# A change to a kernel

A Trainium2 kernel in Tile for eight cores. Each change is traced through the code before it is run; then its result is given, and at the end why.

## The inputs

From the reference program:

~~~python
D_MODEL = 1024
BATCH = 1
SEQ = 256
DEPTH = 2
PLE_DIM = 256
FOX_HEADS = 8
FOX_HEAD_DIM = 64
FOX_WIDTH = FOX_HEADS * FOX_HEAD_DIM
Q_BLOCK = 128
POOL_WINDOWS = (2, 4, 8, 16)
POOL_GROUPS = 4
POOL_GROUP_DIM = 128
POOL_WIDTH = POOL_GROUPS * POOL_GROUP_DIM
GDN_HEADS = 4
GDN_HEAD_DIM = 128
GDN_WIDTH = GDN_HEADS * GDN_HEAD_DIM
GDN_CONV = 4
GDN_CHUNK = 64
N_BRANCHES = 3
IN_SPLITS = (3 * FOX_WIDTH, FOX_HEADS, POOL_WIDTH, 3 * GDN_WIDTH, GDN_HEADS, GDN_HEADS, GDN_WIDTH, N_BRANCHES * D_MODEL)
IN_WIDTH = sum(IN_SPLITS)
PEER_HEADS = 8
PEER_KEYS = 128
PEER_N_EXPERTS = PEER_KEYS * PEER_KEYS
PEER_QUERY_DIM = 256
PEER_HALF = PEER_QUERY_DIM // 2
PEER_TOPK = 16
PEER_TOKEN_BLOCK = 128
DEEPNORM_ALPHA = (2 * DEPTH) ** 0.25
DEEPNORM_BETA = (8 * DEPTH) ** -0.25
LN_EPS = 1e-5
RMS_EPS = 1e-6
L2_EPS = 1e-6
kernel_name = "hybrid_fox_pool_gdn_peer_deepnorm"
~~~

The reference program's inputs, by name, type and shape, before any split over the cores:

~~~text
x: bfloat16 [1, 256, 1024]
p: bfloat16 [2, 1, 256, 256]
w_in: bfloat16 [2, 1024, 7184]
fox_fb: bfloat16 [2, 8]
pool_w: bfloat16 [2, 4, 128, 128]
pool_scale: bfloat16 [2, 512]
gdn_conv: bfloat16 [2, 4, 1, 1536]
gdn_a_log: bfloat16 [2, 4]
gdn_dt_bias: bfloat16 [2, 4]
gdn_norm: bfloat16 [2, 128]
w_branch: bfloat16 [2, 3, 512, 1024]
w_out: bfloat16 [2, 1024, 1024]
ln1_g: bfloat16 [2, 1024]
ln1_b: bfloat16 [2, 1024]
peer_wq: bfloat16 [2, 1024, 2048]
peer_k1: bfloat16 [2, 8, 128, 128]
peer_k2: bfloat16 [2, 8, 128, 128]
peer_u: bfloat16 [2, 16384, 1024]
peer_v: bfloat16 [2, 16384, 1024]
ple_gate: bfloat16 [2, 1024, 1024]
ple_proj: bfloat16 [2, 256, 1024]
ln2_g: bfloat16 [2, 1024]
ln2_b: bfloat16 [2, 1024]
~~~

## The kernel

This version passes the check below. Parts that the changes do not touch are left out, as marked.

~~~python
from contextlib import ExitStack
import ml_dtypes
import numpy as np
import concourse.bass as bass
from concourse import mybir
BF = mybir.dt.bfloat16
F32 = mybir.dt.float32
U32 = mybir.dt.uint32
A = mybir.AluOpType
AF = mybir.ActivationFunctionType
AXX = mybir.AxisListType.X
ALL = ("core_a", "core_b", "hbm")
PAIR = ("core_a", "core_b")
GROUPS = [list(range(8))]
NL = 2
ALPHA = 4 ** 0.25
NEG = -1e30
def input_shard_spec():
    return {
        "fox_fb": (None, ALL),
        "pool_w": (None, PAIR, None, "hbm"),
        "pool_scale": (None, ALL),
# ... lines 23 to 42 left out
    mats = [
        (p == f) * 1.0,
        np.where(f <= p, 0.0, NEG),
        np.where(f >= p, 0.0, NEG),
        (p <= f) * 1.0,
    ]
    for lev in range(7):
# ... lines 50 to 52 left out
    mats = np.stack(mats, axis=1)
# ... lines 54 to 66 left out
def kernel(tc, ins, outs):
    nc = tc.nc
    V, S, G, T, SP = nc.vector, nc.scalar, nc.gpsimd, nc.tensor, nc.sync
    out = outs[0]
    mats_d, band_d, icnt_d = const_tables()
    mats_d = nc.inline_tensor(mats_d, name="c_mats")
    band_d = nc.inline_tensor(band_d, name="c_band")
    icnt_d = nc.inline_tensor(icnt_d, name="c_icnt")
    with ExitStack() as es:
        cst = es.enter_context(tc.sbuf_pool(name="cst", bufs=1))
        wp = es.enter_context(tc.sbuf_pool(name="wp", bufs=1))
        up = es.enter_context(tc.sbuf_pool(name="up", bufs=16))
        vp = es.enter_context(tc.sbuf_pool(name="vp", bufs=10))
        sp_ = es.enter_context(tc.sbuf_pool(name="stg", bufs=6))
        ap_ = es.enter_context(tc.sbuf_pool(name="act", bufs=1))
        psum = {
            "g": es.enter_context(tc.psum_pool(name="pg", bufs=4)),
            "p": es.enter_context(tc.psum_pool(name="pp", bufs=2)),
            "t": es.enter_context(tc.psum_pool(name="pt", bufs=2)),
        }
        def sb(shape, dt, name, pool=None, **k):
            return (pool or ap_).tile(shape, dt, name=name, tag=k.pop("tag", name), **k)
        def ps(shape, dt=F32, tag="p"):
            return psum[tag].tile(shape, dt, name="ps_" + tag, tag=tag)
        def exchange(dst, src, **pat):
            with tc.collective(replica_groups=GROUPS, shared_outs=[dst], sems=1) as cc:
                (recv,) = cc.sems
                inc = cc.remote_dma_broadcast_einops(dst, src, remote_sem=recv, **pat)
                cc.wait_inc(recv, inc, acquire=[dst])
        bulk = []
        gate = []
        def load(dst, src, pace=4):
            ins_ = SP.dma_start(out=dst, in_=src)
            ins_ = getattr(ins_, "ins", ins_)
            info = mybir.DependencyInfo(mybir.DependencyClass.Sync, mybir.DependencyReason.DATA)
            if gate:
                tc.add_manual_dep(ins_, gate[-1].name, info, reason="start of a bulk load")
            if len(bulk) >= pace:
                tc.add_manual_dep(ins_, bulk[-pace].name, info, reason="pace of bulk loads")
            bulk.append(ins_)
        junk = sb([128, 1], F32, "junk", cst)
        zero1 = sb([128, 1], F32, "zero1", cst)
        V.memset(zero1[:], 0.0)
        def preload(func):
            S.activation(junk[:], zero1[:], func)
        def warm(n):
            p = ps([128, 512], tag="t")
            for _ in range(n):
                T.matmul(p[:], lhsT=wz[:, 0:128], rhs=wz[:], start=True, stop=True)
        AG = dict(repeat="R p f -> S p R f")
# ... lines 117 to 122 left out
        mats = sb([128, 11, 128], BF, "mats", cst)
        S.dma_start(out=mats[:, 0:4, :], in_=mats_d[:, 0:4, :])
        ident, fmask, dmask, tri = (mats[:, i, :] for i in range(4))
# ... lines 126 to 131 left out
        def load_w_in(l):
            def cols(dst, c0, n):
                load(dst, w_in[l, :, bass.ds(c0, n)].rearrange("(k p) c -> p k c", p=128), 2 if l else 6)
            wfba = sb([128, 8, 3], BF, f"wfba{l}", wp)
            wg = sb([128, 8, 448], BF, f"wg{l}", wp, tag="wg")
            wf = sb([128, 8, 192], BF, f"wf{l}", wp, tag="wf")
            wpl = sb([128, 8, 128], BF, f"wpl{l}", wp, tag="wpl")
            wgt = sb([128, 8, 384], BF, f"wgt{l}", wp, tag="wgt")
            cols(wfba[:, :, 2:3], h + 3596, 1)
            cols(wfba[:, :, 1:2], h + 3592, 1)
            cols(wfba[:, :, 0:1], pid + 1536, 1)
            cols(wg[:, :, 0:128], h * 128 + 2568, 128)
            if l == 0:
                cv = ins["gdn_conv"]
                def cvrow(dst, c0, n):
                    SP.dma_start(out=dst, in_=cv[:, :, 0, bass.ds(c0, n)].rearrange("l j c -> (l j) c"))
                cvrow(prow[0:8, :], h * 128 + 512, 128)
                cvrow(prow[8:16, :], h * 128, 128)
                cvrow(prow[16:24, 0:64], pid * 64 + 1024, 64)
                cvrow(prow[16:24, 64:128], h * 128 - (pid % 2) * 64 + 1088, 64)
                for i, n in enumerate(("fox_fb", "gdn_a_log", "gdn_dt_bias")):
                    S.dma_start(out=prs[:, i, :], in_=ins[n][:, 0:1].rearrange("l o -> o l").partition_broadcast(128))
            cols(wg[:, :, 128:256], h * 128 + 2056, 128)
            cols(wg[:, :, 256:320], pid * 64 + 3080, 64)
            cols(wg[:, :, 320:384], h * 256 - pid * 64 + 3144, 64)
            if l == 0:
                S.dma_start(out=mats[:, 4:11, :], in_=mats_d[:, 4:11, :])
                for i, n in enumerate(("ln1_g", "ln1_b", "ln2_g", "ln2_b")):
                    SP.dma_start(out=prowb[2 * i : 2 * i + 2, :], in_=ins[n][:, :])
                SP.dma_start(out=prowb[8:10, 0:64], in_=ins["gdn_norm"][:, :])
                SP.dma_start(out=prowb[10:12, 64:128], in_=ins["pool_scale"][:, :])
            for i in range(3):
                cols(wf[:, :, i * 64 : i * 64 + 64], pid * 64 + 512 * i, 64)
            cols(wg[:, :, 384:448], pid * 64 + 3600, 64)
            cols(wpl[:], h * 128 + 1544, 128)
            for i in range(3):
                cols(wgt[:, :, i * 128 : i * 128 + 128], pid * 128 + 4112 + 1024 * i, 128)
            return wfba, wg, wf, wpl, wgt
        w0 = load_w_in(0)
        xo = sb([128, 2, 128], BF, "xo")
        SP.dma_start(out=xo[:], in_=ins["x"][0, :, bass.ds(pid * 128, 128)].rearrange("(b p) c -> p b c", p=128))
        band = sb([128, 2, 256], BF, "band", cst)
        SP.dma_start(out=band[:], in_=band_d[bass.ds((pid // 2) * 256, 256), :].rearrange("(b p) c -> p b c", p=128))
        icnt = sb([128, 256], F32, "icnt", cst)
        SP.dma_start(out=icnt[64:128, :], in_=icnt_d[bass.ds((pid // 2) * 64, 64), :])
# ... lines 177 to 183 left out
        identf = sb([128, 128], F32, "identf", cst)
        V.tensor_copy(identf[:], ident)
        nhalf = sb([128, 2], F32, "nhalf", cst)
        G.memset(nhalf[:], -0.5)
        phalf = sb([128, 2], F32, "phalf", cst)
        G.memset(phalf[:], 0.5)
        hT = sb([128, 8, 256], BF, "hT", tag="hT0")
        for i in range(2):
            p = ps([128, 4, 2, 128], BF, "t")
            for k in range(4):
                for b in range(2):
                    T.transpose(p[:, k, b, :], xn[:, b, (4 * i + k) * 128 : (4 * i + k + 1) * 128], ident)
            (S.copy if i else V.tensor_copy)(hT[:, 4 * i : 4 * i + 4, :], p[:].rearrange("p k b c -> p k (b c)"))
        psc = sb([128, NL, 3], F32, "psc", cst)
        V.tensor_copy(psc[:], prs[:].rearrange("p i l -> p l i"))
        nfb = sb([128, NL], F32, "nfb", cst)
        V.tensor_scalar(nfb[:], psc[:, :, 0], -1.0, None, op0=A.mult)
        nea = sb([128, NL], F32, "nea", cst)
        S.activation(nea[:], psc[:, :, 1], AF.Exp)
        V.tensor_scalar(nea[:], nea[:], -1.0, None, op0=A.mult)
        prm = sb([128, 24], F32, "prm", cst)
        pprm = ps([128, 24], BF, "g")
        T.transpose(pprm[:], prow[:], ident[0:24, 0:24])
        V.tensor_copy(prm[:], pprm[:])
        def make_diag(l, eng):
            dg = sb([128, 12, 128], BF, "dg")
            eng.tensor_tensor(
                dg[:].rearrange("p (c j) f -> p c j f", c=3),
                ident.unsqueeze(1).unsqueeze(1).to_broadcast([128, 3, 4, 128]),
                prm[:].rearrange("p (c l j) -> p l c j", c=3, l=2)[:, l].unsqueeze(3).to_broadcast([128, 3, 4, 128]),
                op=A.mult,
            )
            return dg
# ... lines 217 to 223 left out
        def late_setup():
            pprm = ps([128, 12], BF, "t")
            T.transpose(pprm[:], prowb[:], ident[0:12, 0:12])
            V.tensor_copy(prmb[:], pprm[:])
            V.tensor_scalar(zn[:], prmb[:, 8:10], 0.5, None, op0=A.mult)
            V.tensor_scalar(ah[:], xo[:], ALPHA, None, op0=A.mult)
        def load_rest_a(l):
            w = {}
            w["wbA"] = sb([128, 8, 128], BF, f"wbA{l}", wp, tag="wbA")
            w["wbB"] = sb([64, 8, 128], BF, f"wbB{l}", wp, tag="wbB")
            wb = ins["w_branch"]
            for n in range(3):
                dst = w["wbB"][:] if n == 2 else w["wbA"][n * 64 : n * 64 + 64]
                load(dst, wb[l, n].rearrange("(r p) c -> p r c", p=64))
            w["wpw"] = sb([128, 64], BF, f"wpw{l}", wp, tag="wpw")
            load(w["wpw"][:], ins["pool_w"][l, 0])
            w["kk"] = sb([128, 2, 128], BF, f"kk{l}", wp, tag="kk")
            load(w["kk"][:, 0], ins["peer_k1"][l, 0])
            load(w["kk"][:, 1], ins["peer_k2"][l, 0])
            w["plp"] = sb([128, 2, 128], BF, f"plp{l}", wp, tag="plp")
            load(w["plp"][:], ins["ple_proj"][l].rearrange("(k p) c -> p k c", p=128))
            w["pin"] = sb([128, 2, 256], BF, f"pin{l}", wp, tag="pin")
            load(w["pin"][:], ins["p"][l, 0].rearrange("(b p) c -> p b c", p=128))
            w["wo"] = sb([128, 8, 128], BF, f"wo{l}", wp, tag="wo")
            load(w["wo"][:], ins["w_out"][l].rearrange("(k p) c -> p k c", p=128))
            return w
        def load_rest_b(l, w):
            w["wq"] = sb([128, 8, 256], BF, f"wq{l}", wp, tag="wq")
            load(w["wq"][:], ins["peer_wq"][l].rearrange("(k p) c -> p k c", p=128))
            w["plg"] = sb([128, 8, 128], BF, f"plg{l}", wp, tag="plg")
            load(w["plg"][:], ins["ple_gate"][l].rearrange("(k p) c -> p k c", p=128))
            return w
        def load_u(l):
            us = []
            for j in range(16):
                u = sb([128, 1024], BF, f"u{l}_{j}", sp_, tag="ustg")
                load(u[:], ins["peer_u"][l, j * 128 : (j + 1) * 128, :])
                us.append(u)
            return us
        def load_v(l):
            vs = []
            for j in range(16):
                v = sb([128, 1024], BF, f"v{l}_{j}", *((sp_,) if j < 6 else (vp,)), tag="ustg" if j < 6 else "v")
                load(v[:], ins["peer_v"][l, j * 128 : (j + 1) * 128, :])
                vs.append(v)
            return vs
        def small(name, n=2, dt=F32):
            return sb([128, n], dt, name)
        def mixer(l, hT, ah, wts, dg, rest):
            wfba, wg, wf, wpl, wgt = wts
            L = {"rest": rest, "us": us0}
            def proj(dst, w, c0, n, ks=range(8)):
                for k in ks:
                    T.matmul(dst, lhsT=w[:, k, c0 : c0 + n], rhs=hT[:, k, :], start=k == 0, stop=k == 7)
            def blk(b):
                return slice(b * 128, b * 128 + 128)
            def fill_gen():
# ... lines 281 to 364 left out
                for n in range(3):
# ... lines 366 to 378 left out
                    pg = ps([128, 256])
                    proj(pg[:], wgt, n * 128, 128, range(4))
                    yield
                    proj(pg[:], wgt, n * 128, 128, range(4, 8))
                    S.activation(thg[:, n, :], pg[:], AF.Tanh, scale=0.5)
                    yield
                L["uts"] = []
                for j in range(16):
                    if j == 3:
                        pg = prep_peer(l, L["rest"], L)
                        next(pg, None)
                        yield
                    if j == 5:
# ... lines 392 to 399 left out
            fg = fill_gen()
            def fill(n):
                for _ in range(n):
                    if next(fg, "end") == "end":
                        break
# ... lines 405 to 409 left out
            thg = sb([128, 3, 256], F32, "thg")
            xp = sb([128, 3, 260], BF, "xp")
            G.memset(xp[:, :, 0:3], 0.0)
            pf = ps([128, 2, 3], tag="g")
            for b in range(2):
                for k in range(8):
                    T.matmul(pf[:, b, :], lhsT=hT[:, k, blk(b)], rhs=wfba[:, k, :], start=k == 0, stop=k == 7)
            X = sb([128, 2, 2], F32, "spx")
            V.tensor_scalar(X[:, 1, :], pf[:, :, 2], psc[:, l, 2:3], None, op0=A.add)
            V.tensor_scalar(X[:, 0, :], pf[:, :, 0], -1.0, nfb[:, l : l + 1], op0=A.mult, op1=A.add)
            Xa = sb([128, 2, 2], F32, "spa")
            V.scalar_tensor_tensor(Xa[:], X[:], -1.0, X[:], op0=A.mult, op1=A.max)
            S.activation(Xa[:], Xa[:], AF.Exp, scale=-1.0)
            eb = small("eb")
            S.activation(eb[:], pf[:, :, 1], AF.Exp, scale=-1.0)
            S.activation(Xa[:], Xa[:], AF.Ln, bias=1.0)
            preload(AF.Tanh)
            spv = sb([128, 2, 2], F32, "spv")
            V.scalar_tensor_tensor(spv[:], X[:], 0.0, Xa[:], op0=A.max, op1=A.add)
            gsf = sb([128, 2, 2], F32, "gsf")
            V.tensor_scalar(gsf[:, 1, :], spv[:, 1, :], nea[:, l : l + 1], None, op0=A.mult)
            V.tensor_scalar(gsf[:, 0, :], spv[:, 0, :], 8.0, None, op0=A.mult)
            ghl = sb([128, 2, 2, 2], BF, "ghl")
            V.tensor_copy(ghl[:, 0], gsf[:])
            V.tensor_tensor(ghl[:, 1], gsf[:], ghl[:, 0], op=A.subtract)
            def gcol(dst, kind, mat, b, start=False, stop=False):
                for i in range(2):
                    T.matmul(dst, lhsT=ghl[:, i, kind, b : b + 1].to_broadcast([128, 128]), rhs=mat, start=start and i == 0, stop=stop and i == 1)
            beta = small("beta")
            V.tensor_scalar(beta[:], eb[:], 1.0, None, op0=A.add)
            V.reciprocal(beta[:], beta[:])
            kq = sb([128, 2, 256], BF, "kq")
            for i in range(2):
                pk = ps([128, 256], tag="g")
                proj(pk[:], wg, 128 * i, 128)
                xc = (S.copy if i else V.tensor_copy)(xp[:, i, 3:259], pk[:])
            if l:
                gate.append(getattr(xc, "ins", xc))
                L["us"] = load_u(l)
                load_rest_b(l, L["rest"])
            def conv(i):
                pc = ps([128, 256], tag="g")
                for j in range(4):
                    T.matmul(pc[:], lhsT=dg[:, 4 * i + j, :], rhs=xp[:, i, j : j + 256], start=j == 0, stop=j == 3)
                th = sb([128, 256], F32, f"thk{i}")
                S.activation(th[:], pc[:], AF.Tanh, scale=0.5)
                V.scalar_tensor_tensor(kq[:, i, :], th[:], 1.0, pc[:], op0=A.add, op1=A.mult)
# ... lines 457 to 471 left out
            dec = sb([128, 3, 128], F32, "dec")
# ... lines 473 to 486 left out
            ss = small("ss")
            V.reciprocal(ss[:], sk[:])
            V.tensor_tensor(ss[:], ss[:], beta[:], op=A.mult)
            hs = small("hs")
            G.tensor_tensor(hs[:], sk[:], phalf[:], op=A.pow)
            G.tensor_scalar(hs[:], hs[:], 0.5, None, op0=A.mult)
            fill(2)
            Lp = sb([128, 3, 128], BF, "Lp")
            V.scalar_tensor_tensor(Lp[:, 0:2, :], pKK[:, 0:2, :], ss[:, 0:1], dec[:, 0:2, :], op0=A.mult, op1=A.mult)
            V.scalar_tensor_tensor(Lp[:, 2, :], pKK[:, 2, :], ss[:, 1:2], dec[:, 2, :], op0=A.mult, op1=A.mult)
            BT = sb([128, 7, 2, 128], BF, "BT", tag="d4")
            Ld = Lp[:, 0:3:2, :]
            for lev in range(7):
                (V if lev < 2 else G).tensor_tensor(BT[:, lev], Ld, mats[:, 4 + lev, :].unsqueeze(1).to_broadcast([128, 2, 128]), op=A.mult)
            X2 = [sb([128, 2, 128], BF, f"Tx{b}", tag=f"Tx{b}0") for b in range(2)]
            for b in range(2):
                V.tensor_tensor(X2[b][:, 1], ident, BT[:, 0, b, :], op=A.subtract)
            for b in range(2):
                pB = ps([128, 128], tag="g")
                T.matmul(pB[:], lhsT=BT[:, 0, b, :], rhs=ident, start=True, stop=True)
                V.tensor_tensor(X2[b][:, 0], ident, pB[:], op=A.subtract)
            G.tensor_tensor(kqs[:, 1], kq[:, 1], kq[:, 1], op=A.mult)
            fill(1)
            pKQ = ps([128, 3, 128])
            T.matmul(pKQ[:, 0:2, :].rearrange("p a b -> p (a b)"), lhsT=kq[:, 0, blk(0)], rhs=kq[:, 1, :], start=True, stop=True)
            T.matmul(pKQ[:, 2, :], lhsT=kq[:, 0, blk(1)], rhs=kq[:, 1, blk(1)], start=True, stop=True)
            Ap = sb([128, 3, 128], BF, "Ap")
            V.scalar_tensor_tensor(Ap[:, 0:2, :], pKQ[:, 0:2, :], ss[:, 0:1], dec[:, 0:2, :], op0=A.mult, op1=A.mult)
            V.scalar_tensor_tensor(Ap[:, 2, :], pKQ[:, 2, :], ss[:, 1:2], dec[:, 2, :], op0=A.mult, op1=A.mult)
            for lev in range(1, 7):
                P1s = []
                for b in range(2):
                    p1 = ps([128, 128], tag="g")
                    T.matmul(p1[:], lhsT=BT[:, lev, b, :], rhs=X2[b][:, 0, :], start=True, stop=True)
                    P1 = sb([128, 128], BF, f"P1{b}")
                    S.copy(P1[:], p1[:])
                    P1s.append(P1)
                fill(1)
                for b in range(2):
                    P1 = P1s[b]
                    p2 = ps([128, 2, 128], tag="g")
                    Xn = sb([128, 2, 128], BF, f"Tx{b}", tag=f"Tx{b}{lev % 2}")
                    T.matmul(p2[:, 1, :], lhsT=P1[:], rhs=X2[b][:, 1, :], start=True, stop=True)
                    if lev < 6:
                        T.matmul(p2[:, 0, :], lhsT=X2[b][:, 1, :], rhs=P1[:], start=True, stop=True)
                        V.tensor_tensor(Xn[:], X2[b][:], p2[:], op=A.subtract)
                    else:
                        V.tensor_tensor(Xn[:, 1], X2[b][:, 1], p2[:, 1], op=A.subtract)
                    X2[b] = Xn
                fill(1)
            wv = sb([128, 2, 128], BF, "wv")
            pw = ps([128, 128], tag="g")
            T.matmul(pw[:], lhsT=X2[0][:, 1, :], rhs=r[:, 0, :], start=True, stop=True)
            V.tensor_copy(wv[:, 0, :], pw[:])
            psq = ps([128, 2], tag="g")
            for b in range(2):
                T.matmul(psq[:, b : b + 1], lhsT=kqs[:, 1, blk(b)], rhs=onesb[:], start=True, stop=True)
            cq = small("cq")
            V.tensor_scalar(cq[:], psq[:], 4e-6, 1.28e-4, op0=A.add, op1=A.mult)
# ... lines 546 to 548 left out
            T.matmul(pm[:], lhsT=Lp[:, 1, :], rhs=wv[:, 0, :], start=True, stop=True)
            r2 = sb([128, 128], BF, "r2")
            V.tensor_tensor(r2[:], r[:, 1, :], pm[:], op=A.subtract)
            T.matmul(po[:, 0, :], lhsT=Ap[:, 0, :], rhs=wv[:, 0, :], start=True, stop=True)
            fill(1)
            pw1 = ps([128, 128], tag="g")
            T.matmul(pw1[:], lhsT=X2[1][:, 1, :], rhs=r2[:], start=True, stop=True)
            S.copy(wv[:, 1, :], pw1[:])
            T.matmul(po[:, 1, :], lhsT=Ap[:, 1, :], rhs=wv[:, 0, :], start=True, stop=False)
            fill(1)
            T.matmul(po[:, 1, :], lhsT=Ap[:, 2, :], rhs=wv[:, 1, :], start=False, stop=True)
            so = small("so")
            osq = sb([128, 2, 128], BF, "osq")
# ... lines 562 to 566 left out
            on = sb([128, 2, 64], BF, "on")
# ... lines 568 to 579 left out
            def branch(w, a, lo, hi):
                p = ps([128, 256], tag="g")
                for R in range(8):
                    T.matmul(p[:], lhsT=w[lo:hi, R, :], rhs=a[lo:hi, R, :], start=R == 0, stop=R == 7)
                return p
            m0 = sb([128, 256], F32, "m0")
            m1 = sb([128, 256], F32, "m1")
            p = branch(rest["wbA"], L["ag1"], 0, 64)
            V.scalar_tensor_tensor(m0[:], thg[:, 0, :], 1.0, p[:], op0=A.add, op1=A.mult)
            p = branch(rest["wbA"], L["ag1"], 64, 128)
            V.scalar_tensor_tensor(m1[:], thg[:, 1, :], 1.0, p[:], op0=A.add, op1=A.mult)
            V.tensor_tensor(m0[:], m0[:], m1[:], op=A.add)
            fill(1)
            p = branch(rest["wbB"], ag2, 0, 64)
            m2 = sb([128, 256], F32, "m2", tag="thv")
            V.scalar_tensor_tensor(m2[:], thg[:, 2, :], 1.0, p[:], op0=A.add, op1=A.mult)
            mg = sb([128, 256], BF, "mg")
            V.tensor_tensor(mg[:], m0[:], m2[:], op=A.add)
            mT = sb([128, 8, 256], BF, "mT", tag="b4")
            exchange(mT[:], mg[:], **AG)
# ... lines 600 to 627 left out
        def ln_rows(l, which, n):
            return [lnf[:, l, 2 * which + i, :].unsqueeze(1).to_broadcast([128, n, 128]) for i in range(2)]
        def ln_T(l, which, xh, n):
            p = [ps([128, 128], tag="g") for _ in range(n)]
            for i in range(n):
                T.transpose(p[i][:], xh[:, i, :], identf[:])
            c = which * 4 + l
            return p, prmb[:, c : c + 1], prmb[:, c + 2 : c + 3]
        def ln1(l, y, fill):
            xh = ln_core(l, 0, y, (0, 1), lambda: fill(6))
            hi = sb([128, 256], BF, "ho")
# ... lines 639 to 646 left out
            hT = sb([128, 8, 256], BF, "hT", tag="hT1")
            hL = sb([128, 8, 256], BF, "hL", tag="a4")
            with tc.collective(replica_groups=GROUPS, shared_outs=[hT[:], hL[:]], sems=2) as cc:
                r1, r2 = cc.sems
                i1 = cc.remote_dma_broadcast_einops(hT[:], hi[:], remote_sem=r1, **AG)
                i2 = cc.remote_dma_broadcast_einops(hL[:], lo[:], remote_sem=r2, **AG)
                cc.wait_inc(r1, i1, acquire=[hT[:]])
                cc.wait_inc(r2, i2, acquire=[hL[:]])
            fill(30)
            if l == 0:
# ... lines 657 to 664 left out
        def ln2_block(l, y, b, last, hT, ah):
# ... lines 666 to 677 left out
            p, g, bb = ln_T(l, 1, xh, 1)
            ho = sb([128, 128], BF, f"ho2{b}")
            S.activation(ho[:], p[0][:], AF.Identity, scale=g, bias=bb)
            exchange(hT[:, :, b * 128 : b * 128 + 128], ho[:], **AG)
            G.tensor_tensor(ah[:, b, :], xh[:, 0], lnf[:, l, 2, :], op=A.mult)
            G.tensor_tensor(ah[:, b, :], ah[:, b, :], lnf[:, l, 3, :], op=A.add)
        def prep_peer(l, rest, L):
            kT = sb([128, 2, 128], BF, "kT")
            p = ps([128, 2, 128], BF)
# ... lines 687 to 703 left out
        def peer(l, hT, hL, ah, L):
# ... lines 705 to 708 left out
            def act(j0, j1):
                for jp in range(j0, j1):
                    p = ps([128, 2, 256])
                    for jj in range(2):
                        for k in range(8):
                            T.matmul(p[:, jj, :], lhsT=uts[2 * jp + jj][:, k, :], rhs=hT[:, k, :], start=k == 0, stop=k == 7)
                    S.activation(gact[:, 2 * jp : 2 * jp + 2, :], p[:], AF.Gelu)
            pq = ps([128, 2, 256])
            for i in range(2):
                for k in range(16):
                    T.matmul(pq[:, i, :], lhsT=rest["wq"][:, k % 8, i * 128 : i * 128 + 128], rhs=(hL if k // 8 else hT)[:, k % 8, :], start=k == 0, stop=k == 15)
            qT = sb([128, 2, 256], BF, "qT", tag="kq")
            gate.append(getattr(qc := S.copy(qT[:], pq[:]), "ins", qc))
            vs = load_v(l)
            nxt = None
            if l < NL - 1:
                nxt = (load_w_in(l + 1), make_diag(l + 1, G), load_rest_a(l + 1))
            act(0, 1)
            qL = sb([128, 2, 256], BF, "qL", tag="m0")
            V.tensor_tensor(qL[:], pq[:], qT[:], op=A.subtract)
            psc_ = [ps([128, 2, 128], tag="g") for _ in range(2)]
            for b in range(2):
                for i in range(2):
                    T.matmul(psc_[b][:, i, :], lhsT=qT[:, i, b * 128 : b * 128 + 128], rhs=kT[:, i, :], start=True, stop=False)
                    T.matmul(psc_[b][:, i, :], lhsT=qL[:, i, b * 128 : b * 128 + 128], rhs=kT[:, i, :], start=False, stop=True)
            d3s = {}
            def topk(b):
# ... lines 736 to 746 left out
                cand = sb([128, 16, 16], F32, f"cand{b}", tag=("dec", "pr")[b])
# ... lines 748 to 760 left out
                xr = sb([128, 2, 16, 16], BF, f"xr{b}", tag=("xr", "m0")[b])
# ... lines 762 to 773 left out
                yield
                V.max_index(pos[:, 8:16], tv[:, 8:16], ctmp[:])
                yield
                ntm = small(f"ntm{b}", 1)
                V.tensor_scalar(ntm[:], tv[:, 0:1], -1.0, None, op0=A.mult)
                yield
                wt = sb([128, 16], F32, f"wt{b}")
                wsum = small(f"wsum{b}", 1)
                G.tensor_scalar(ntm[:], ntm[:], 0.5, None, op0=A.mult)
                th = sb([128, 16], F32, f"wth{b}")
                S.activation(th[:], tv[:], AF.Tanh, bias=ntm[:], scale=0.5)
                G.tensor_scalar(wt[:], th[:], 1.0, None, op0=A.add)
                G.tensor_scalar(th[:], th[:], -1.0, 1.0, op0=A.mult, op1=A.add)
                kd = sb([128, 2, 16], U32, f"kd{b}")
                V.tensor_scalar(kd[:, 0, :], pos[:], 4, None, op0=A.logical_shift_right)
# ... lines 789 to 794 left out
                eq = sb([128, 2, 16, 16], BF, f"eq{b}", tag=("eq", "fqk")[b])
# ... lines 796 to 799 left out
                    op=A.is_equal,
                )
                yield
                V.reciprocal(th[:], th[:])
                yield
                G.tensor_tensor(wt[:], wt[:], th[:], op=A.mult)
                V.tensor_tensor(eq[:], eq[:], xr[:], op=A.mult)
                yield
                R3 = sb([128, 3, 16], BF, f"R3{b}")
                n = 8
                while n > 1:
                    V.tensor_tensor(eq[:, :, 0:n, :], eq[:, :, 0:n, :], eq[:, :, n : 2 * n, :], op=A.add)
                    yield
                    n //= 2
                V.tensor_tensor(R3[:, 0:2, :], eq[:, :, 0, :], eq[:, :, 1, :], op=A.add)
                yield
                V.tensor_reduce(wsum[:], wt[:], axis=AXX, op=A.add)
                yield
                V.reciprocal(wsum[:], wsum[:])
                yield
                V.tensor_scalar(R3[:, 2, :], wt[:], wsum[:], None, op0=A.mult)
                yield
                pr3 = ps([16, 3, 128], BF, "t")
# ... lines 823 to 831 left out
            def onehots(b):
                def bc(f):
                    return d3s[b][:, f, :].unsqueeze(1).to_broadcast([128, 128, 16])
                O2 = sb([128, 128, 16], BF, "O2", tag="a4")
                V.tensor_tensor(O2[:], iorep[:], bc(1), op=A.is_equal)
                O1 = sb([128, 128, 16], BF, "O1", tag="b4")
                V.tensor_tensor(O1[:], iorep[:], bc(0), op=A.is_equal)
                V.tensor_tensor(O1[:], O1[:], bc(2), op=A.mult)
                OO[b] = O2, O1
            def build_w(b):
                O2, O1 = OO[b]
                Ws = sb([128, 8, 16, 16], BF, f"Ws{b}", tag=("d4", "Ws1")[b])
                for q in range(4):
                    p = ps([128, 4, 128], tag="g")
                    for t in range(4):
                        T.matmul(p[:, t, :], lhsT=O2[:, :, 4 * q + t], rhs=O1[:, :, 4 * q + t], start=True, stop=True)
                    dst = Ws[:].rearrange("p s i t -> p t (s i)")[:, 4 * q : 4 * q + 4, :]
                    (V.tensor_copy if q == 3 else S.copy)(dst, p[:])
                wr = sb([128, 8, 256], BF, f"Wr{b}", tag=("c4", "Wr1")[b])
                exchange(wr[:], Ws[:].rearrange("p s i t -> p s (i t)"), **A2A)
                Wr[b] = wr
            def gate_mul(b):
                gb = gact[:, :, b * 128 : b * 128 + 128].rearrange("p j (r t) -> p j r t", t=16)
                wb = Wr[b][:].rearrange("p r (j t) -> p j r t", t=16)
                for q in range(4):
                    V.tensor_tensor(gb[:, 4 * q : 4 * q + 4], gb[:, 4 * q : 4 * q + 4], wb[:, 4 * q : 4 * q + 4], op=A.mult)
            base = sb([128, 2, 128], F32, "base", tag="thz")
            def ple():
                ppg = ps([128, 2, 128])
                for b in range(2):
                    for k in range(8):
                        T.matmul(ppg[:, b, :], lhsT=hT[:, k, b * 128 : b * 128 + 128], rhs=rest["plg"][:, k, :], start=k == 0, stop=k == 7)
                thp = sb([128, 2, 128], F32, "thp", tag="kqs")
                S.activation(thp[:], ppg[:], AF.Tanh, scale=0.5)
                G.tensor_tensor(base[:], thp[:], pj[:], op=A.mult)
                G.tensor_tensor(base[:], base[:], pj[:], op=A.add)
                G.tensor_tensor(base[:], base[:], ah[:], op=A.add)
            def step(g):
                next(g, None)
# ... lines 871 to 873 left out
            for n, b in enumerate(order):
                if n % 9 == 0 and n_act < 6:
                    act(n_act, n_act + 1)
                    n_act += 1
                step(tk[b])
            onehots(0)
            act(6, 7)
            build_w(0)
            onehots(1)
            act(7, 8)
            build_w(1)
            gate_mul(0)
            ple()
            y = sb([128, 2, 128], F32, "y2", tag="y")
            frs = []
            nhT = nah = None
            if l < NL - 1:
                nhT = sb([128, 8, 256], BF, "hT", tag="hT0")
                nah = sb([128, 2, 128], F32, "ah", tag="ah0")
            def finish(b):
                p = ps([128, 128], tag="g")
                for R in range(8):
                    T.matmul(p[:], lhsT=ident, rhs=frs[b][:, R, :], start=R == 0, stop=R == 7)
                V.tensor_tensor(y[:, b, :], base[:, b, :], p[:], op=A.add)
                yield from ln2_block(l, y, b, l == NL - 1, nhT, nah)
            fin0 = finish(0)
            for b in range(2):
                fo = sb([128, 8, 128], BF, f"fo{b}", tag=("thg", "e2")[b])
                pv = [ps([128, 512]) for _ in range(2)]
                for j in range(16):
                    if b and j == 6:
                        next(fin0, None)
                    if b and j == 13:
                        next(fin0, None)
                    for hf in range(2):
                        T.matmul(pv[hf][:], lhsT=gact[:, j, b * 128 : b * 128 + 128], rhs=vs[j][:, hf * 512 : hf * 512 + 512], start=j == 0, stop=j == 15)
# ... lines 910 to 924 left out
        rest0 = load_rest_a(0)
        us0 = load_u(0)
        for i, n in enumerate(("ln1_g", "ln1_b", "ln2_g", "ln2_b")):
            SP.dma_start(out=lnr[:, :, i, :], in_=ins[n][:, :].partition_broadcast(128))
        load_rest_b(0, rest0)
        with tc.manual_schedule(engines={mybir.EngineType.PE, mybir.EngineType.DVE, mybir.EngineType.Activation}):
            nxt = (w0, dg, rest0)
            for l in range(NL):
                y, L = mixer(l, hT, ah, *nxt)
                hT, ah, hL = ln1(l, y, L["fill"])
                hT, ah, nxt = peer(l, hT, hL, ah, L)
~~~

## The check

Each version is built for the chip and then run in the instruction-level simulator with its race detector on. The run must end, and the outputs must be finite and agree with the reference within bounds. A version can fail by a data race, a semaphore race, a deadlock, NaN or inf, wrong values, a read of memory that it has not written, or a refusal by the build. The simulator fills memory that was never written with NaN and refuses most reads of bytes that still belong to an earlier tile. Tile gives a tile its slot at its first write; tiles of one tag take their slots in the order in which the code first writes them, while other ready work may be reordered; a deadlock over slots is found when the kernel is built. The race detector takes semaphore waits and drains, with what follows from them, as order. Queue order serves between TensorE's matmuls and transposes, except in the row-tile case below; on another engine it does not order a compute instruction's write after an earlier compute instruction's read, whatever the distance. It also counts as data races, when nothing orders them, two engines on one PSUM bank and 32-partition quadrant, reads included; two matmuls from different row tiles of one tiling mode into one bank and quadrant; and two Pool instructions in which different Q7 cores both read or both write the same 16 partitions, the cores being counted from each operand's start partition. A wait on an engine's compute instruction covers its earlier compute instructions. Most reads of SBUF or PSUM bytes last written under another tensor's name are refused, padding included.

## Change 1, to the kernel above

~~~diff
--- before.py
+++ after.py
@@ -76,8 +76,7 @@
         cst = es.enter_context(tc.sbuf_pool(name="cst", bufs=1))
         wp = es.enter_context(tc.sbuf_pool(name="wp", bufs=1))
         up = es.enter_context(tc.sbuf_pool(name="up", bufs=16))
-        vp = es.enter_context(tc.sbuf_pool(name="vp", bufs=10))
-        sp_ = es.enter_context(tc.sbuf_pool(name="stg", bufs=6))
+        sp_ = es.enter_context(tc.sbuf_pool(name="stg", bufs=16))
         ap_ = es.enter_context(tc.sbuf_pool(name="act", bufs=1))
         psum = {
             "g": es.enter_context(tc.psum_pool(name="pg", bufs=4)),
@@ -105,10 +104,10 @@
                 tc.add_manual_dep(ins_, bulk[-pace].name, info, reason="pace of bulk loads")
             bulk.append(ins_)
         junk = sb([128, 1], F32, "junk", cst)
-        zero1 = sb([128, 1], F32, "zero1", cst)
-        V.memset(zero1[:], 0.0)
+        half1 = sb([128, 1], F32, "half1", cst)
+        V.memset(half1[:], 0.5)
         def preload(func):
-            S.activation(junk[:], zero1[:], func)
+            S.activation(junk[:], half1[:], func)
         def warm(n):
             p = ps([128, 512], tag="t")
             for _ in range(n):
@@ -139,8 +138,8 @@
             wgt = sb([128, 8, 384], BF, f"wgt{l}", wp, tag="wgt")
             cols(wfba[:, :, 2:3], h + 3596, 1)
             cols(wfba[:, :, 1:2], h + 3592, 1)
+            cols(wg[:, :, 0:128], h * 128 + 2568, 128)
             cols(wfba[:, :, 0:1], pid + 1536, 1)
-            cols(wg[:, :, 0:128], h * 128 + 2568, 128)
             if l == 0:
                 cv = ins["gdn_conv"]
                 def cvrow(dst, c0, n):
@@ -155,7 +154,7 @@
             cols(wg[:, :, 256:320], pid * 64 + 3080, 64)
             cols(wg[:, :, 320:384], h * 256 - pid * 64 + 3144, 64)
             if l == 0:
-                S.dma_start(out=mats[:, 4:11, :], in_=mats_d[:, 4:11, :])
+                SP.dma_start(out=mats[:, 4:11, :], in_=mats_d[:, 4:11, :])
                 for i, n in enumerate(("ln1_g", "ln1_b", "ln2_g", "ln2_b")):
                     SP.dma_start(out=prowb[2 * i : 2 * i + 2, :], in_=ins[n][:, :])
                 SP.dma_start(out=prowb[8:10, 0:64], in_=ins["gdn_norm"][:, :])
@@ -187,6 +186,7 @@
         G.memset(nhalf[:], -0.5)
         phalf = sb([128, 2], F32, "phalf", cst)
         G.memset(phalf[:], 0.5)
+        warm(6)
         hT = sb([128, 8, 256], BF, "hT", tag="hT0")
         for i in range(2):
             p = ps([128, 4, 2, 128], BF, "t")
@@ -199,6 +199,7 @@
         nfb = sb([128, NL], F32, "nfb", cst)
         V.tensor_scalar(nfb[:], psc[:, :, 0], -1.0, None, op0=A.mult)
         nea = sb([128, NL], F32, "nea", cst)
+        preload(AF.Ln)
         S.activation(nea[:], psc[:, :, 1], AF.Exp)
         V.tensor_scalar(nea[:], nea[:], -1.0, None, op0=A.mult)
         prm = sb([128, 24], F32, "prm", cst)
@@ -256,14 +257,14 @@
         def load_u(l):
             us = []
             for j in range(16):
-                u = sb([128, 1024], BF, f"u{l}_{j}", sp_, tag="ustg")
+                u = sb([128, 1024], BF, f"u{l}_{j}", sp_, tag="v")
                 load(u[:], ins["peer_u"][l, j * 128 : (j + 1) * 128, :])
                 us.append(u)
             return us
         def load_v(l):
             vs = []
             for j in range(16):
-                v = sb([128, 1024], BF, f"v{l}_{j}", *((sp_,) if j < 6 else (vp,)), tag="ustg" if j < 6 else "v")
+                v = sb([128, 1024], BF, f"v{l}_{j}", sp_, tag="v")
                 load(v[:], ins["peer_v"][l, j * 128 : (j + 1) * 128, :])
                 vs.append(v)
             return vs
@@ -381,6 +382,7 @@
                     yield
                     proj(pg[:], wgt, n * 128, 128, range(4, 8))
                     S.activation(thg[:, n, :], pg[:], AF.Tanh, scale=0.5)
+                    L["gates"] = n
                     yield
                 L["uts"] = []
                 for j in range(16):
@@ -410,6 +412,8 @@
             thg = sb([128, 3, 256], F32, "thg")
             xp = sb([128, 3, 260], BF, "xp")
             G.memset(xp[:, :, 0:3], 0.0)
+            if l == 0:
+                warm(5)
             pf = ps([128, 2, 3], tag="g")
             for b in range(2):
                 for k in range(8):
@@ -422,16 +426,25 @@
             S.activation(Xa[:], Xa[:], AF.Exp, scale=-1.0)
             eb = small("eb")
             S.activation(eb[:], pf[:, :, 1], AF.Exp, scale=-1.0)
-            S.activation(Xa[:], Xa[:], AF.Ln, bias=1.0)
-            preload(AF.Tanh)
-            spv = sb([128, 2, 2], F32, "spv")
-            V.scalar_tensor_tensor(spv[:], X[:], 0.0, Xa[:], op0=A.max, op1=A.add)
-            gsf = sb([128, 2, 2], F32, "gsf")
-            V.tensor_scalar(gsf[:, 1, :], spv[:, 1, :], nea[:, l : l + 1], None, op0=A.mult)
-            V.tensor_scalar(gsf[:, 0, :], spv[:, 0, :], 8.0, None, op0=A.mult)
-            ghl = sb([128, 2, 2, 2], BF, "ghl")
-            V.tensor_copy(ghl[:, 0], gsf[:])
-            V.tensor_tensor(ghl[:, 1], gsf[:], ghl[:, 0], op=A.subtract)
+            for i in range(2):
+                pk = ps([128, 256], tag="g")
+                proj(pk[:], wg, 128 * i, 128)
+                xc = V.tensor_copy(xp[:, i, 3:259], pk[:])
+                if i == 0:
+                    S.activation(Xa[:], Xa[:], AF.Ln, bias=1.0)
+                    preload(AF.Tanh)
+                    spv = sb([128, 2, 2], F32, "spv")
+                    V.scalar_tensor_tensor(spv[:], X[:], 0.0, Xa[:], op0=A.max, op1=A.add)
+                    gsf = sb([128, 2, 2], F32, "gsf")
+                    V.tensor_scalar(gsf[:, 1, :], spv[:, 1, :], nea[:, l : l + 1], None, op0=A.mult)
+                    V.tensor_scalar(gsf[:, 0, :], spv[:, 0, :], 8.0, None, op0=A.mult)
+                    ghl = sb([128, 2, 2, 2], BF, "ghl")
+                    V.tensor_copy(ghl[:, 0], gsf[:])
+                    V.tensor_tensor(ghl[:, 1], gsf[:], ghl[:, 0], op=A.subtract)
+            if l:
+                gate.append(getattr(xc, "ins", xc))
+                L["us"] = load_u(l)
+                load_rest_b(l, L["rest"])
             def gcol(dst, kind, mat, b, start=False, stop=False):
                 for i in range(2):
                     T.matmul(dst, lhsT=ghl[:, i, kind, b : b + 1].to_broadcast([128, 128]), rhs=mat, start=start and i == 0, stop=stop and i == 1)
@@ -439,14 +452,6 @@
             V.tensor_scalar(beta[:], eb[:], 1.0, None, op0=A.add)
             V.reciprocal(beta[:], beta[:])
             kq = sb([128, 2, 256], BF, "kq")
-            for i in range(2):
-                pk = ps([128, 256], tag="g")
-                proj(pk[:], wg, 128 * i, 128)
-                xc = (S.copy if i else V.tensor_copy)(xp[:, i, 3:259], pk[:])
-            if l:
-                gate.append(getattr(xc, "ins", xc))
-                L["us"] = load_u(l)
-                load_rest_b(l, L["rest"])
             def conv(i):
                 pc = ps([128, 256], tag="g")
                 for j in range(4):
@@ -490,53 +495,54 @@
             hs = small("hs")
             G.tensor_tensor(hs[:], sk[:], phalf[:], op=A.pow)
             G.tensor_scalar(hs[:], hs[:], 0.5, None, op0=A.mult)
-            fill(2)
             Lp = sb([128, 3, 128], BF, "Lp")
-            V.scalar_tensor_tensor(Lp[:, 0:2, :], pKK[:, 0:2, :], ss[:, 0:1], dec[:, 0:2, :], op0=A.mult, op1=A.mult)
-            V.scalar_tensor_tensor(Lp[:, 2, :], pKK[:, 2, :], ss[:, 1:2], dec[:, 2, :], op0=A.mult, op1=A.mult)
+            for b in range(2):
+                V.scalar_tensor_tensor(Lp[:, 2 * b, :], pKK[:, 2 * b, :], ss[:, b : b + 1], dec[:, 2 * b, :], op0=A.mult, op1=A.mult)
             BT = sb([128, 7, 2, 128], BF, "BT", tag="d4")
             Ld = Lp[:, 0:3:2, :]
             for lev in range(7):
                 (V if lev < 2 else G).tensor_tensor(BT[:, lev], Ld, mats[:, 4 + lev, :].unsqueeze(1).to_broadcast([128, 2, 128]), op=A.mult)
-            X2 = [sb([128, 2, 128], BF, f"Tx{b}", tag=f"Tx{b}0") for b in range(2)]
-            for b in range(2):
-                V.tensor_tensor(X2[b][:, 1], ident, BT[:, 0, b, :], op=A.subtract)
+            X2 = [[sb([128, 128], BF, f"Tx{b}{c}", tag=f"Tx{b}{c}0") for c in range(2)] for b in range(2)]
+            for b in range(2):
+                V.tensor_tensor(X2[b][1][:], ident, BT[:, 0, b, :], op=A.subtract)
             for b in range(2):
                 pB = ps([128, 128], tag="g")
                 T.matmul(pB[:], lhsT=BT[:, 0, b, :], rhs=ident, start=True, stop=True)
-                V.tensor_tensor(X2[b][:, 0], ident, pB[:], op=A.subtract)
+                V.tensor_tensor(X2[b][0][:], ident, pB[:], op=A.subtract)
             G.tensor_tensor(kqs[:, 1], kq[:, 1], kq[:, 1], op=A.mult)
-            fill(1)
-            pKQ = ps([128, 3, 128])
-            T.matmul(pKQ[:, 0:2, :].rearrange("p a b -> p (a b)"), lhsT=kq[:, 0, blk(0)], rhs=kq[:, 1, :], start=True, stop=True)
-            T.matmul(pKQ[:, 2, :], lhsT=kq[:, 0, blk(1)], rhs=kq[:, 1, blk(1)], start=True, stop=True)
-            Ap = sb([128, 3, 128], BF, "Ap")
-            V.scalar_tensor_tensor(Ap[:, 0:2, :], pKQ[:, 0:2, :], ss[:, 0:1], dec[:, 0:2, :], op0=A.mult, op1=A.mult)
-            V.scalar_tensor_tensor(Ap[:, 2, :], pKQ[:, 2, :], ss[:, 1:2], dec[:, 2, :], op0=A.mult, op1=A.mult)
             for lev in range(1, 7):
                 P1s = []
                 for b in range(2):
                     p1 = ps([128, 128], tag="g")
-                    T.matmul(p1[:], lhsT=BT[:, lev, b, :], rhs=X2[b][:, 0, :], start=True, stop=True)
+                    T.matmul(p1[:], lhsT=BT[:, lev, b, :], rhs=X2[b][0][:], start=True, stop=True)
                     P1 = sb([128, 128], BF, f"P1{b}")
-                    S.copy(P1[:], p1[:])
+                    S.activation(P1[:], p1[:], AF.Copy, scale=-1.0)
                     P1s.append(P1)
-                fill(1)
+                if lev == 1:
+                    pKQ = ps([128, 3, 128])
+                    T.matmul(pKQ[:, 0:2, :].rearrange("p a b -> p (a b)"), lhsT=kq[:, 0, blk(0)], rhs=kq[:, 1, :], start=True, stop=True)
+                    T.matmul(pKQ[:, 2, :], lhsT=kq[:, 0, blk(1)], rhs=kq[:, 1, blk(1)], start=True, stop=True)
+                    Ap = sb([128, 3, 128], BF, "Ap")
+                    V.scalar_tensor_tensor(Lp[:, 1, :], pKK[:, 1, :], ss[:, 0:1], dec[:, 1, :], op0=A.mult, op1=A.mult)
+                else:
+                    fill(1)
                 for b in range(2):
-                    P1 = P1s[b]
-                    p2 = ps([128, 2, 128], tag="g")
-                    Xn = sb([128, 2, 128], BF, f"Tx{b}", tag=f"Tx{b}{lev % 2}")
-                    T.matmul(p2[:, 1, :], lhsT=P1[:], rhs=X2[b][:, 1, :], start=True, stop=True)
-                    if lev < 6:
-                        T.matmul(p2[:, 0, :], lhsT=X2[b][:, 1, :], rhs=P1[:], start=True, stop=True)
-                        V.tensor_tensor(Xn[:], X2[b][:], p2[:], op=A.subtract)
-                    else:
-                        V.tensor_tensor(Xn[:, 1], X2[b][:, 1], p2[:, 1], op=A.subtract)
+                    P1, X = P1s[b], X2[b]
+                    Xn = [None, None]
+                    for c in range(2) if lev < 6 else (1,):
+                        p2 = ps([128, 128], tag="g")
+                        T.matmul(p2[:], lhsT=X[1][:] if c == 0 else P1[:], rhs=P1[:] if c == 0 else X[1][:], start=True, stop=False)
+                        T.matmul(p2[:], lhsT=ident, rhs=X[c][:], start=False, stop=True)
+                        Xn[c] = sb([128, 128], BF, f"Tx{b}{c}", tag=f"Tx{b}{c}{lev % 2}")
+                        (S.copy if c and lev < 6 else V.tensor_copy)(Xn[c][:], p2[:])
                     X2[b] = Xn
+                if lev == 1:
+                    V.scalar_tensor_tensor(Ap[:, 0:2, :], pKQ[:, 0:2, :], ss[:, 0:1], dec[:, 0:2, :], op0=A.mult, op1=A.mult)
+                    V.scalar_tensor_tensor(Ap[:, 2, :], pKQ[:, 2, :], ss[:, 1:2], dec[:, 2, :], op0=A.mult, op1=A.mult)
                 fill(1)
             wv = sb([128, 2, 128], BF, "wv")
             pw = ps([128, 128], tag="g")
-            T.matmul(pw[:], lhsT=X2[0][:, 1, :], rhs=r[:, 0, :], start=True, stop=True)
+            T.matmul(pw[:], lhsT=X2[0][1][:], rhs=r[:, 0, :], start=True, stop=True)
             V.tensor_copy(wv[:, 0, :], pw[:])
             psq = ps([128, 2], tag="g")
             for b in range(2):
@@ -552,7 +558,7 @@
             T.matmul(po[:, 0, :], lhsT=Ap[:, 0, :], rhs=wv[:, 0, :], start=True, stop=True)
             fill(1)
             pw1 = ps([128, 128], tag="g")
-            T.matmul(pw1[:], lhsT=X2[1][:, 1, :], rhs=r2[:], start=True, stop=True)
+            T.matmul(pw1[:], lhsT=X2[1][1][:], rhs=r2[:], start=True, stop=True)
             S.copy(wv[:, 1, :], pw1[:])
             T.matmul(po[:, 1, :], lhsT=Ap[:, 1, :], rhs=wv[:, 0, :], start=True, stop=False)
             fill(1)
@@ -582,6 +588,8 @@
                 for R in range(8):
                     T.matmul(p[:], lhsT=w[lo:hi, R, :], rhs=a[lo:hi, R, :], start=R == 0, stop=R == 7)
                 return p
+            while L.get("gates", -1) < 1:
+                fill(1)
             m0 = sb([128, 256], F32, "m0")
             m1 = sb([128, 256], F32, "m1")
             p = branch(rest["wbA"], L["ag1"], 0, 64)
@@ -589,7 +597,8 @@
             p = branch(rest["wbA"], L["ag1"], 64, 128)
             V.scalar_tensor_tensor(m1[:], thg[:, 1, :], 1.0, p[:], op0=A.add, op1=A.mult)
             V.tensor_tensor(m0[:], m0[:], m1[:], op=A.add)
-            fill(1)
+            while L.get("gates", -1) < 2:
+                fill(1)
             p = branch(rest["wbB"], ag2, 0, 64)
             m2 = sb([128, 256], F32, "m2", tag="thv")
             V.scalar_tensor_tensor(m2[:], thg[:, 2, :], 1.0, p[:], op0=A.add, op1=A.mult)
@@ -678,6 +687,7 @@
             p, g, bb = ln_T(l, 1, xh, 1)
             ho = sb([128, 128], BF, f"ho2{b}")
             S.activation(ho[:], p[0][:], AF.Identity, scale=g, bias=bb)
+            preload(AF.Ln)
             exchange(hT[:, :, b * 128 : b * 128 + 128], ho[:], **AG)
             G.tensor_tensor(ah[:, b, :], xh[:, 0], lnf[:, l, 2, :], op=A.mult)
             G.tensor_tensor(ah[:, b, :], ah[:, b, :], lnf[:, l, 3, :], op=A.add)
@@ -713,19 +723,24 @@
                         for k in range(8):
                             T.matmul(p[:, jj, :], lhsT=uts[2 * jp + jj][:, k, :], rhs=hT[:, k, :], start=k == 0, stop=k == 7)
                     S.activation(gact[:, 2 * jp : 2 * jp + 2, :], p[:], AF.Gelu)
-            pq = ps([128, 2, 256])
+            qT = sb([128, 2, 256], BF, "qT", tag="kq")
+            qL = sb([128, 2, 256], BF, "qL", tag="m0")
+            pq = [ps([128, 256], tag="g") for _ in range(2)]
+            for k in range(16):
+                if k < 8:
+                    for i in range(2):
+                        T.matmul(pq[i][:], lhsT=rest["wq"][:, k, i * 128 : i * 128 + 128], rhs=hT[:, k, :], start=k == 0, stop=False)
             for i in range(2):
-                for k in range(16):
-                    T.matmul(pq[:, i, :], lhsT=rest["wq"][:, k % 8, i * 128 : i * 128 + 128], rhs=(hL if k // 8 else hT)[:, k % 8, :], start=k == 0, stop=k == 15)
-            qT = sb([128, 2, 256], BF, "qT", tag="kq")
-            gate.append(getattr(qc := S.copy(qT[:], pq[:]), "ins", qc))
+                for k in range(8):
+                    T.matmul(pq[i][:], lhsT=rest["wq"][:, k, i * 128 : i * 128 + 128], rhs=hL[:, k, :], start=False, stop=k == 7)
+                qc = S.copy(qT[:, i, :], pq[i][:])
+                V.tensor_tensor(qL[:, i, :], pq[i][:], qT[:, i, :], op=A.subtract)
+            gate.append(getattr(qc, "ins", qc))
             vs = load_v(l)
             nxt = None
             if l < NL - 1:
                 nxt = (load_w_in(l + 1), make_diag(l + 1, G), load_rest_a(l + 1))
             act(0, 1)
-            qL = sb([128, 2, 256], BF, "qL", tag="m0")
-            V.tensor_tensor(qL[:], pq[:], qT[:], op=A.subtract)
             psc_ = [ps([128, 2, 128], tag="g") for _ in range(2)]
             for b in range(2):
                 for i in range(2):
@@ -775,11 +790,10 @@
                 V.max_index(pos[:, 8:16], tv[:, 8:16], ctmp[:])
                 yield
                 ntm = small(f"ntm{b}", 1)
-                V.tensor_scalar(ntm[:], tv[:, 0:1], -1.0, None, op0=A.mult)
+                V.tensor_scalar(ntm[:], tv[:, 0:1], -0.5, None, op0=A.mult)
                 yield
                 wt = sb([128, 16], F32, f"wt{b}")
                 wsum = small(f"wsum{b}", 1)
-                G.tensor_scalar(ntm[:], ntm[:], 0.5, None, op0=A.mult)
                 th = sb([128, 16], F32, f"wth{b}")
                 S.activation(th[:], tv[:], AF.Tanh, bias=ntm[:], scale=0.5)
                 G.tensor_scalar(wt[:], th[:], 1.0, None, op0=A.add)
@@ -800,19 +814,15 @@
                     op=A.is_equal,
                 )
                 yield
+                V.tensor_tensor(eq[:], eq[:], xr[:], op=A.mult)
+                yield
+                R3 = sb([128, 3, 16], BF, f"R3{b}")
                 V.reciprocal(th[:], th[:])
                 yield
+                with nc.allow_low_precision(reason="one nonzero term per sum"):
+                    V.tensor_reduce(R3[:, 0:2, :], eq[:].rearrange("p a m c -> p a c m"), axis=AXX, op=A.add)
+                yield
                 G.tensor_tensor(wt[:], wt[:], th[:], op=A.mult)
-                V.tensor_tensor(eq[:], eq[:], xr[:], op=A.mult)
-                yield
-                R3 = sb([128, 3, 16], BF, f"R3{b}")
-                n = 8
-                while n > 1:
-                    V.tensor_tensor(eq[:, :, 0:n, :], eq[:, :, 0:n, :], eq[:, :, n : 2 * n, :], op=A.add)
-                    yield
-                    n //= 2
-                V.tensor_tensor(R3[:, 0:2, :], eq[:, :, 0, :], eq[:, :, 1, :], op=A.add)
-                yield
                 V.tensor_reduce(wsum[:], wt[:], axis=AXX, op=A.add)
                 yield
                 V.reciprocal(wsum[:], wsum[:])
@@ -836,8 +846,9 @@
                 V.tensor_tensor(O2[:], iorep[:], bc(1), op=A.is_equal)
                 O1 = sb([128, 128, 16], BF, "O1", tag="b4")
                 V.tensor_tensor(O1[:], iorep[:], bc(0), op=A.is_equal)
+                OO[b] = O2, O1
+                yield
                 V.tensor_tensor(O1[:], O1[:], bc(2), op=A.mult)
-                OO[b] = O2, O1
             def build_w(b):
                 O2, O1 = OO[b]
                 Ws = sb([128, 8, 16, 16], BF, f"Ws{b}", tag=("d4", "Ws1")[b])
@@ -876,14 +887,16 @@
                     act(n_act, n_act + 1)
                     n_act += 1
                 step(tk[b])
-            onehots(0)
+            for _ in onehots(0):
+                pass
             act(6, 7)
             build_w(0)
-            onehots(1)
+            oh1 = onehots(1)
+            next(oh1)
             act(7, 8)
-            build_w(1)
+            ple()
             gate_mul(0)
-            ple()
+            next(oh1, None)
             y = sb([128, 2, 128], F32, "y2", tag="y")
             frs = []
             nhT = nah = None
@@ -901,6 +914,8 @@
                 fo = sb([128, 8, 128], BF, f"fo{b}", tag=("thg", "e2")[b])
                 pv = [ps([128, 512]) for _ in range(2)]
                 for j in range(16):
+                    if b == 0 and j == 4:
+                        build_w(1)
                     if b and j == 6:
                         next(fin0, None)
                     if b and j == 13:
@@ -927,7 +942,7 @@
         for i, n in enumerate(("ln1_g", "ln1_b", "ln2_g", "ln2_b")):
             SP.dma_start(out=lnr[:, :, i, :], in_=ins[n][:, :].partition_broadcast(128))
         load_rest_b(0, rest0)
-        with tc.manual_schedule(engines={mybir.EngineType.PE, mybir.EngineType.DVE, mybir.EngineType.Activation}):
+        with tc.manual_schedule(engines={mybir.EngineType.PE, mybir.EngineType.DVE, mybir.EngineType.Activation, mybir.EngineType.Pool}):
             nxt = (w0, dg, rest0)
             for l in range(NL):
                 y, L = mixer(l, hT, ah, *nxt)
~~~

### Trace

1. Hunks in order.
 - Pools: `vp` goes, `stg` has 16 slots, and u and v share tag "v".
 - `half1` (0.5) replaces `zero1`; `preload(AF.Ln)` is added twice.
 - Two load lines swap, and `mats[:, 4:11]` loads from SP.
 - `warm(6)` and `warm(5)` are added, on PSUM tag "t".
 - `L["gates"] = n` goes into the fill generator, with two `while` loops that wait for it.
 - The k/q projection moves before the softplus chain.
 - `Lp` is split, and `X2` becomes four [128,128] tiles with tags `Tx{b}{c}{0/1}`. `P1` is negated, the identity matmul adds `X`, and `pKQ`/`Ap` move into lev 1.
 - Several `fill` calls go.
 - `pq` becomes two "g" tiles.
 - topk: -0.5 is folded in, and one reduce replaces the add tree.
 - `onehots` becomes a generator, `ple` comes earlier, and `build_w(1)` moves to b == 0, j == 4.
 - Pool joins the manual schedule.

2. Slots of tag "v". `load_u(0)` writes 16 tiles into 16 slots. `load_v(0)` needs the u0 tiles released, and their readers are the fill steps that make `uts`, which are written before `act` reads `uts`. `load_u(1)` comes in mixer 1, after `T.matmul(pv[hf][:], ... rhs=vs[j]...)` for both b in peer 0. The same holds for v1 after u1. Each first write follows its predecessor's last reader in code order. Space: 10 + 6 slots of 2048 bytes become 16 of 2048, so the total is unchanged. The `Tx` tiles go from 4 of 512 bytes to 8 of 256. No growth.

3. Does `preload(AF.Ln)` make an infinity? The input is `V.memset(half1[:], 0.5)`, and ln 0.5 is finite; with the old zero it would have been -inf. `junk` is only written, by ScalarE. That is the reason for the rename.

4. The warm matmuls read `wz`, which is defined in left-out lines, and write "t" tiles that nobody reads. Both calls are complete before the next "t" tile, so each slot frees after its last matmul. All writes into one tile are TensorE writes from one row tile.

5. Moved projection. `pf` is in one "g" slot, and `pk` takes a second and a third; there are 4. `pf`'s readers (`X`, `eb`) are written earlier than `pk`. `xp[:, i, 3:259]` is written by VectorE while the `memset` covers columns 0:3, so the bytes are disjoint. `Xa` is written by Exp, then by Ln, and then read in `spv`: the order is unchanged. `ghl` exists before `gcol` is called. `xc` is the i = 1 copy when it is appended to `gate`.

6. `Lp`. At b = 0 slice 0 uses `ss[:, 0:1]`; at b = 1 slice 2 uses `ss[:, 1:2]`. Slice 1, at lev 1, uses `ss[:, 0:1]` and `dec[:, 1, :]`, as before. `Ld = Lp[:, 0:3:2, :]` reads slices 0 and 2 only, both written. Slice 1's visible reader is `lhsT=Lp[:, 1, :]` into `pm`, after the loop. So nothing visible reads it early.

7. PSUM "p" has two slots. Can `pKK`, a half-done fill tile and `pKQ` need three? `pKK`'s allocation is in left-out lines; suppose it has tag "p". `pKQ`'s matmul would then wait for `pKK`'s last reader, the slice-1 `scalar_tensor_tensor`, which is written after it. That reader is on VectorE. Its own inputs are `pKK`, `ss` and `dec`, and the VectorE work in front of it needs only `BT[:, 0]` and the `pB` matmuls, which precede `pKQ` on TensorE. It can run while TensorE waits. It frees the slot, so there is no cycle. The open fill tile is touched only at the `fill(1)` that ends lev 1, after `Ap` has read `pKQ`.

8. The recurrence. Old: X1' = X1 - P1ᵀX1 and X0' = X0 - X1ᵀP1. New: `P1 = -p1`, so c = 1 gives P1ᵀX1 + X1 and c = 0 gives X1ᵀP1 + X0, with `ident` as lhsT. The values are the same up to rounding, since the sum is formed in fp32 PSUM. The first matmul has start=True and the second start=False in the same bank, so the second adds, as the Trainium skill states for `first_mm`. Both write the full 128 partitions.
 - lev 1 writes tags `..1`. lev 2 writes `..0`, whose initial holder was last read in lev 1.
 - lev 6 runs only c = 1: tag `Tx{b}10`, VectorE copy. Afterwards `X2[0][1]` and `X2[1][1]` are read; the `None` at index 0 is not.
 - Within a level c = 0 writes a new tile while c = 1 reads the old `X`, so nothing is overwritten too soon.

 "g" slots: two p1 tiles, then four p2 tiles, each evacuated by a copy that needs only earlier matmuls. `AF.Copy` with an immediate scale is the affine input the Trainium skill gives an ACTIVATE. The name `X` now hides `spx`; its last visible reader is `spv`, earlier.

9. The fill loops. Can `while L.get("gates", -1) < 2: fill(1)` spin for ever? The generator sets gates 0, 1, 2 before it ends, so each loop ends. `thg[:, n, :]` is written before `L["gates"] = n`, so `thg[:, 0]` and `thg[:, 1]` precede `m0` and `m1`, and `thg[:, 2]` precedes `m2`. `L["ag1"]` is set in left-out code, which cannot be checked; the gates loop takes the generator at least through everything ahead of it. Removed fills number about four before this point (fill(2), one before `pKQ`, one in lev 1). The later `fill(6)` and `fill(30)` remain, and whether the generator is exhausted at `peer` depends partly on left-out lines.

10. `pq`. Two banks, k = 0..7 with `hT`, start at k == 0; then 8 matmuls with `hL`, stop at the last. The sum has the same 16 terms. ScalarE reads `pq[0]` while TensorE writes `pq[1]`: different banks. VectorE's read of `pq[i]` needs `qT[:, i, :]`, which ScalarE's copy writes, so the two do not meet in a bank. Four "g" slots serve pq (2) and `psc_` (2). `qL` on tag "m0" follows `mg`'s read and precedes `xr1` on that tag. Closed.

11. topk. `ntm = -0.5 * tv[:, 0]` equals the old product. The tree summed `eq` over dim 2 (m); `"p a m c -> p a c m"` puts m innermost and reduces it to [128, 2, 16], the shape of `R3[:, 0:2, :]`. bf16 output is wrapped in `allow_low_precision`. `th` is reciprocated before Pool's `wt *= th`, and `wsum` reads `wt` after it. Fewer yields: 6 become 3 there, and `step` uses `next(g, None)`, so a shorter generator is harmless.

12. One-hots. `next(oh1)` writes O2 and O1 and sets `OO[1]`. The slots a4/b4 were last read by `build_w(0)`, which is earlier. `next(oh1, None)` multiplies O1. `build_w(1)` at j == 4 reads them afterwards. It uses "g" tiles while the two `pv` tiles hold "p", and the flags of one bank do not touch another. `gate_mul(1)` is not printed before the loop, nor in its shown body, so it lies in the left-out lines after it; `Wr[1]` is then set. `ple` reads `hT`, `pj` and `ah` and writes `base` ahead of `finish`.

13. Pool in written order. Every Pool instruction depends on instructions written earlier, and each exchange sends before it waits, alike on all cores. The tag slots examined above are also released by earlier code. No visible cycle across Pool, VectorE, ScalarE and TensorE follows, and Tile still generates the waits.

14. Weighing. No visible line gives a fault. The riskiest new access is `pKQ`'s write while `pKK` is still unread; it is closed by the slice-1 `Lp` instruction being on VectorE, with inputs that do not need `pKQ`. Remaining doubt lies in the left-out fill code and in Pool's fixed order around collectives. The forecast is that the version passes.

Verdict before the run: it passes the check (chance of passing: 77 in 100).

### Result

The version passed the check.

## Why change 1 passed

A near version produced NaN or inf:

~~~text
concourse.bass_interp.WorkerFailure: Worker process crashed during simulation: 1 (exit code 1), 2 (exit code 1), 3 (exit code 1), 4 (exit code 1), 5 (exit code 1), 6 (exit code 1), 7 (exit code 1), 8 (exit code 1)
Worker 1 raised bass_rust.NonfiniteError: dt.float32@zero1_119_set:[[1, 128], [1, 1]]_acted has 128 nonfinite elements, 100%
(The other workers' errors are in this exception's `raised`, and on stderr.)
~~~

From that version to this one:

~~~diff
--- before.py
+++ after.py
@@ -105,8 +105,8 @@
             bulk.append(ins_)
         junk = sb([128, 1], F32, "junk", cst)
-        zero1 = sb([128, 1], F32, "zero1", cst)
-        V.memset(zero1[:], 0.0)
+        half1 = sb([128, 1], F32, "half1", cst)
+        V.memset(half1[:], 0.5)
         def preload(func):
-            S.activation(junk[:], zero1[:], func)
+            S.activation(junk[:], half1[:], func)
         def warm(n):
             p = ps([128, 512], tag="t")
@@ -383,4 +383,5 @@
                     proj(pg[:], wgt, n * 128, 128, range(4, 8))
                     S.activation(thg[:, n, :], pg[:], AF.Tanh, scale=0.5)
+                    L["gates"] = n
                     yield
                 L["uts"] = []
@@ -588,4 +589,6 @@
                     T.matmul(p[:], lhsT=w[lo:hi, R, :], rhs=a[lo:hi, R, :], start=R == 0, stop=R == 7)
                 return p
+            while L.get("gates", -1) < 1:
+                fill(1)
             m0 = sb([128, 256], F32, "m0")
             m1 = sb([128, 256], F32, "m1")
@@ -595,5 +598,6 @@
             V.scalar_tensor_tensor(m1[:], thg[:, 1, :], 1.0, p[:], op0=A.add, op1=A.mult)
             V.tensor_tensor(m0[:], m0[:], m1[:], op=A.add)
-            fill(1)
+            while L.get("gates", -1) < 2:
+                fill(1)
             p = branch(rest["wbB"], ag2, 0, 64)
             m2 = sb([128, 256], F32, "m2", tag="thv")
~~~

The place where this change could most easily have broken is the new `preload(AF.Ln)`. A preload only runs `func` on a constant tile into `junk`, so the constant must lie in the domain of every function passed. `V.memset(half1[:], 0.5)` keeps it right: ln 0.5 is about -0.69, and Tanh of 0.5 is finite too.

The near version kept `zero1` filled with 0.0. Its message names `zero1_119_set` "_acted" with 128 nonfinite elements, 100%: one value per partition, each ln 0. Nothing reads `junk` in the printed lines, yet the simulator rejects the nonfinite result where it arises.

The gates lines differ as well. They tie each read of `thg[:, n, :]` to its Tanh: `L["gates"] = n` stands after the activation, and the loops before `m0` and before `branch(rest["wbB"], ag2, 0, 64)` run fill until gates 1 and 2 are set. Several `fill` calls were removed, so without the loops the reads could come before the writes; the message does not reach that far, and that effect is not run separately.

The deciding rule, that a nonfinite activation result stops the run, comes from the message.

On a chip. No chip run of this version is shown, and a pass in the simulator leaves that open.

The trace in hindsight. The forecast was right. Step 3 decided it: ln 0.5 is finite, "with the old zero it would have been -inf", which the near version's message bears out. Step 9 closed the second risk, the reads of `thg`. One summary line is wrong. Step 1 says the k/q projection "moves before the softplus chain"; only its i = 0 half does, since the lines from Ln to `ghl` stand under `if i == 0:` and so are written ahead of the i = 1 half. Step 5's checks hold in that order too. Steps 7 and 9 rested on left-out lines (`pKK`'s tag, the fill generator) and step 13 on a general claim about Pool order; the pass settles for the simulator that no deadlock or early read follows there.

To carry over. When a change adds a function to a dummy activation that preloads tables, check that the dummy input lies in that function's domain, even if nothing reads the output. When it removes calls that advance a generator, check that each value the generator writes still precedes its first read.
